# A change to a kernel

A Trainium2 kernel in Tile. Each change is traced through the code before it is run; then its result is given, and at the end why.

## The inputs

From the reference program:

~~~python
D_MODEL = 1024
BATCH = 1
SEQ = 512
DEPTH = 2
GRID_W = 64
CTX_LEN = 256
EPS = 1e-6
CONV_W = 3
W_GROUP = D_MODEL // 4
MIX_WIDTH = 4 * W_GROUP
S5_CH = 16
S5_GROUPS = W_GROUP // S5_CH
S5_STATE = 64
HY_ORDER = 2
HY_BANDS = 16
HY_EMB = 1 + 2 * HY_BANDS
HY_HIDDEN = 64
HY_TARGET = 1e-2
HY_FAST_PCT = 0.3
HY_SLOW_PCT = 1.5
RET_HEADS = 4
RET_DK = W_GROUP // RET_HEADS
RET_DV = W_GROUP // RET_HEADS
RET_CHUNK = 128
RET_ROPE_BASE = 10000.0
RET_DECAY_MIN_EXP = 5.0
RET_DECAY_MAX_EXP = 12.0
MLA_HEADS = 4
MLA_NOPE = 64
MLA_ROPE = 32
MLA_V = W_GROUP // MLA_HEADS
MLA_Q_RANK = 192
MLA_KV_RANK = 128
MLA_QK = MLA_NOPE + MLA_ROPE
Q_BLOCK = 128
ROPE_BASE = 10000.0
D_FF = 2816
OFF_HY = W_GROUP
OFF_RET = OFF_HY + 3 * W_GROUP
OFF_MLA = OFF_RET + 4 * W_GROUP
IN_WIDTH = OFF_MLA + MLA_Q_RANK + MLA_KV_RANK + MLA_ROPE
kernel_name = 'hybrid_parallel_heads_dit_block'
~~~

The reference program's inputs, by name, type and shape:

~~~text
x: float32 [1, 512, 1024]
c: float32 [1, 1024]
ctx: float32 [1, 256, 1024]
c_ctx: float32 [1024]
ada_w: float32 [2, 1024, 6144]
ada_b: float32 [2, 6144]
norm_g: float32 [2, 4, 1024]
w_in: float32 [2, 1024, 2400]
w_out: float32 [2, 1024, 1024]
s5_lam_re: float32 [2, 2, 16, 64]
s5_lam_im: float32 [2, 2, 16, 64]
s5_log_dt: float32 [2, 2, 16]
s5_b_re: float32 [2, 2, 16, 64, 16]
s5_b_im: float32 [2, 2, 16, 64, 16]
s5_c_re: float32 [2, 2, 16, 16, 64]
s5_c_im: float32 [2, 2, 16, 16, 64]
s5_d: float32 [2, 256]
s5_glu_w: float32 [2, 256, 256]
s5_glu_b: float32 [2, 256]
hy_conv_w: float32 [2, 3, 768]
hy_conv_b: float32 [2, 768]
hy_w1: float32 [2, 33, 64]
hy_b1: float32 [2, 64]
hy_w2: float32 [2, 64, 64]
hy_b2: float32 [2, 64]
hy_w3: float32 [2, 64, 1024]
hy_freq: float32 [2, 64]
hy_deltas: float32 [2, 1024]
hy_bias: float32 [2, 2, 256]
ret_decay_exp: float32 [2, 2, 4]
ret_gn_g: float32 [2, 256]
mla_q_norm_g: float32 [2, 192]
mla_kv_norm_g: float32 [2, 128]
mla_w_uq: float32 [2, 192, 384]
mla_w_ukv: float32 [2, 128, 512]
ffn_w_up: float32 [2, 1024, 5632]
ffn_conv_w: float32 [2, 3, 5632]
ffn_conv_b: float32 [2, 5632]
ffn_w_down: float32 [2, 2816, 1024]
~~~

## The kernel

This version passes the check below. Parts that the changes do not touch are left out, as marked.

~~~python
import math
from contextlib import ExitStack, contextmanager
import numpy as np
import concourse.bass as bass
import concourse.tile as tile
from concourse import mybir
from concourse._compat import with_exitstack
F32 = mybir.dt.float32
F32R = mybir.dt.float32r
I32 = mybir.dt.int32
AF = mybir.ActivationFunctionType
ALU = mybir.AluOpType
AX = mybir.AxisListType
PSUM = bass.MemoryType.PSUM
DRAM = bass.MemoryType.DRAM
L = 2
D = 1024
NC, NL = 256, 512
NT = NC + NL
KD = D // 128
DFF = 2816
NFF = DFF // 128
EPS = 1e-6
NCH = NT // 8
MAGIC = 12582912.0
TWO_PI = 6.283185
INV_2PI = 1.0 / (2.0 * math.pi)
CW1, CW2, CW3 = 6.28125, 0.0019350051879882812, 3.019916050561773e-07
R2 = math.sqrt(0.5)
FFG = [4, 2, 4, 4, 4, 4]
WPRIO = 300
W_ADA, W_H, W_A, W_A2, W_B = 1, 5, (2, 2), (1, 1), (2, 2)
W_PREP, W_SPEC, ORDER = 5, 3, ("rs", "sr")
JOBS = ("grmh", "hrmg")
REUSE = "pool"
QUEUES = "ssssassssp"
W_START = "xaxaxapasapasaaa"
TLS = False
W_FF = 1
N_OPEN = (3, 3)
NMM = 4
def _c(a):
    return np.ascontiguousarray(a, dtype=np.float32)
def _dft_tables(n):
    n2 = 2 * n
    R = n2 // 128
# ... lines 47 to 50 left out
    alt = (-1.0) ** np.arange(128)
    lo = q < 64
    w0 = 2 * np.pi * (R * q) * t1 / n2
    w4 = 2 * np.pi * (R * (q - 64) + h) * t1 / n2
    cA0 = np.where(lo, np.cos(w0), 0.0)
    cA4 = np.where(lo, 0.0, np.cos(w4))
    sA0 = np.where(lo, -np.sin(w0), 0.0)
    sA0[:, 0] = alt
    sA4 = np.where(lo, 0.0, -np.sin(w4))
    nyq = cA0.copy()
    nyq[:, 0] = alt
# ... lines 62 to 83 left out
def _consts():
# ... lines 85 to 108 left out
    out["rrope"] = np.stack([np.concatenate([c, c, c, c]), np.concatenate([-s, s, -s, s])], 1)
    row = np.repeat(np.arange(NL // 64), 64).astype(f)
    col = np.tile(np.arange(64), NL // 64).astype(f)
    ifr = (f(10000.0) ** (-np.arange(8, dtype=f) / f(8))).astype(f)
    ang = np.concatenate([row[:, None] * ifr, col[:, None] * ifr], -1)
    c, s = np.cos(ang).T, np.sin(ang).T
    out["mrope"] = np.stack([np.concatenate([c, c] * 4), np.concatenate([-s, s] * 4)], 1)
# ... lines 116 to 118 left out
    out["rzeta"] = np.stack([127 - p, p], 1)
    return {"k_" + k: _c(v) for k, v in out.items()}
def _pt(v):
    v = np.asarray(v)
    n = v.shape[-1] // 128
    return np.moveaxis(v.reshape(v.shape[:-1] + (n, 128)), -1, 0)
def _wtiles(w, nk):
    l, k, n = w.shape
    return _c(w.reshape(l, nk, 128, n // 128, 128).transpose(0, 3, 2, 1, 4))
def _layout(inp):
    inp = {k: np.asarray(v) for k, v in inp.items()}
    o = {}
    xall = np.concatenate([inp["ctx"][0], inp["x"][0]], axis=0)
    o["x"] = _c(xall.T.reshape(KD, 128, NT).transpose(1, 0, 2))
    o["c"] = _c(np.stack([inp["c"][0], inp["c_ctx"]], -1).reshape(KD, 128, 2).transpose(1, 0, 2))
    aw = inp["ada_w"]
    o["ada_w"] = _c(aw[0].reshape(KD, 128, 3, 2, 1024).transpose(2, 0, 3, 1, 4))
    o["ada_t"] = _c(aw[1].T.reshape(48, 128, D))
    o["c_row"] = _c(np.stack([inp["c"][0], inp["c_ctx"]]))
    o["ada_b"] = _c(_pt(inp["ada_b"]))
    o["norm_g"] = _c(_pt(inp["norm_g"]))
    w = inp["w_in"]
    m0 = 2048
    kr = np.arange(m0 + 320, m0 + 352)
    cols = np.concatenate([np.arange(0, 2048), np.arange(m0, m0 + 192), kr, kr[16:], kr[:16],
                           np.arange(m0 + 192, m0 + 320)])
    o["w_in"] = _wtiles(w[:, :, cols], KD)
    wv = w[:, :, 1536:1792].reshape(L, 2, 4, 128, 256)
    o["w_v"] = _c(wv.transpose(0, 1, 3, 2, 4).reshape(L, 2, 128, 1024))
    o["w_out"] = _wtiles(inp["w_out"], KD)
    wu = inp["ffn_w_up"]
# ... lines 150 to 153 left out
    for g in FFG:
        blocks.append(wd[:, t0:t0 + g].transpose(0, 2, 3, 1, 4).reshape(L, 128, KD * g * 128))
        t0 += g
    o["w_down"] = _c(np.concatenate(blocks, -1))
    fv = np.concatenate([inp["ffn_conv_w"], inp["ffn_conv_b"][:, None]], 1)
    o["ffn_v"] = _c(_pt(fv.reshape(L, 4, 2 * DFF)).transpose(0, 1, 3, 2))
    hv = np.concatenate([inp["hy_conv_w"], inp["hy_conv_b"][:, None]], 1)
    o["hy_v"] = _c(_pt(hv).transpose(0, 1, 3, 2))
    o["vec256"] = _c(_pt(np.stack([inp["s5_d"], inp["s5_glu_b"], inp["ret_gn_g"]], 1)))
    qn = np.zeros((L, 3, 128), np.float32)
    qn[:, 0] = inp["mla_q_norm_g"][:, :128]
    qn[:, 1, :64] = inp["mla_q_norm_g"][:, 128:]
    qn[:, 2] = inp["mla_kv_norm_g"]
    o["mla_g"] = _c(qn.transpose(2, 0, 1))
    wq = inp["mla_w_uq"].reshape(L, 192, 4, 96)
    nope = wq[..., :64].reshape(L, 192, 256)
# ... lines 170 to 177 left out
    def dup(v):
        v = v.transpose(3, 0, 1, 2)
        return np.concatenate([v, v], 0).reshape(128, L, 32)
    def pair(v):
        v = v.reshape(L, 2, 8, 2, 64).transpose(3, 4, 0, 1, 2)
        return v.reshape(128, L, 16)
# ... lines 184 to 199 left out
FILL, W_T = (8, 17), 1
@with_exitstack
def tile_kernel(ctx, tc, I, out, dbg=None, upto=None):
    nc = tc.nc
    act, dve, pe, pool, sp = nc.scalar, nc.vector, nc.tensor, nc.gpsimd, nc.sync
    qa, qs, qv, qb, qy, qh, qc, qm, qw, qp = [dict(s=sp, a=act, p=pool)[c] for c in QUEUES]
    names = [0]
    def nm(s):
        names[0] += 1
        return f"{s}_{names[0]}"
    def new(p, shape, tag, dt=F32, **kw):
        return p.tile(list(shape), dt, tag=tag, name=nm(tag), **kw)
    def mkpool(name, **kw):
        return tc.tile_pool(name=nm(name), bufs=1, reuse_waits=REUSE, **kw)
    def tap(name, ap, a, b, k=None):
        if dbg is not None and name in dbg:
            d = dbg[name] if k is None else dbg[name][:, k]
            sp.dma_start(d[..., a:b], ap)
    con = ctx.enter_context(tc.tile_pool(name="con", bufs=1))
    dr = ctx.enter_context(tc.tile_pool(name="dr", bufs=1, space=DRAM))
    wp = ctx.enter_context(tc.tile_pool(name="wp", bufs=1))
    hp = ctx.enter_context(tc.tile_pool(name="hp", bufs=1))
    psp = ctx.enter_context(tc.tile_pool(name="psp", bufs=1, space=PSUM))
    def mm_ps():
        return new(psp, [128, 512], "mm", bufs=NMM)
    def sm_ps():
        return new(psp, [128, 512], "sm", bufs=8 - NMM)
    def st_tile(dt=F32):
        return new(wp, [128, NT], "st", dt, bufs=4)
    def cload(name, shape):
        t = new(con, shape, "c_" + name)
        late_loads.append((t, I[name]))
        return t
    late_loads = []
    ident = cload("k_ident", [128, 128])
# ... lines 235 to 250 left out
    ng = cload("norm_g", [128, L, 4, KD])
    adab = cload("ada_b", [128, L, 48])
# ... lines 253 to 256 left out
    OFF, LEN = (0, NC), (NC, NL)
    SUBS = {0: [(0, 0)], 1: [(1, 0), (1, 256)]}
    def load_raw(src, n=1024):
        raw = new(wp, [128, 1024], "wr", bufs=3)
        qw.dma_start(raw[:, :n], src)
        return raw
    def split_w(raw, hi, lo):
        act.copy(hi, raw)
        dve.tensor_tensor(lo, raw, hi.bitcast(F32), ALU.subtract)
    def load_w(src):
        with tc.high_priority(offset=WPRIO):
            raw = load_raw(src)
            hi = new(wp, [128, 1024], "wh", F32R, bufs=3)
            lo = new(wp, [128, 1024], "wl", F32R, bufs=3)
            split_w(raw, hi, lo)
        return hi, lo
    def blk(w, n=128):
        return lambda k: (w[0][:, k * n:(k + 1) * n], w[1][:, k * n:(k + 1) * n])
    def passes(W, ks):
        n = len(ks)
        for i, k in enumerate(ks):
            wh, wl = W(k)
            yield wh, k, 0, i == 0, False
            yield wh, k, 1, False, False
            yield wl, k, 0, False, i == n - 1
    def dense(W, X, ks, segs, fine=False, outs=None):
        if outs is None:
            outs = {s: mm_ps()[:, :LEN[s]] for s in segs}
# ... lines 285 to 294 left out
    class Job:
        def __init__(self, W, X, ks, segs, room):
            self.a, self.room, self.outs = (W, X, ks), room, {1: mm_ps()}
            self.todo = [x for s in segs for x in SUBS[s]]
        def part(self, s, h):
            W, X, ks = self.a
            if s not in self.outs:
                self.outs[s] = self.room()
            for w, k, j, f, z in passes(W, ks):
                pe.matmul(self.outs[s][:, h:h + 256], w, X(k, s, j)[:, h:h + 256], start=f, stop=z)
            self.todo.remove((s, h))
        def rest(self):
            while self.todo:
                self.part(*self.todo[0])
            return self.outs
    def ctx_room():
        b = []
        def room():
            if not b:
                ps = mm_ps()
                b.extend((ps[:, 256:], ps[:, :256]))
            return b.pop()
        return room
    opened = {}
    def open_jobs(keys, srcs, H, segs):
        room = ctx_room()
        for k, src in zip(keys, srcs):
            opened[k] = Job(blk(load_w(src)), of(H), range(KD), segs(k), room)
        subs = [x for s in (1, 0) for x in SUBS[s]]
        for x in subs[:-1] if any(0 in segs(k) for k in keys) else subs[:1]:
            for k in keys:
                opened[k].part(*x)
                yield
    def product(key, src, H, segs):
        if key in opened:
            return opened.pop(key).rest()
        return dense(blk(load_w(src)), of(H), range(KD), segs)
    def of(H):
        return lambda k, s, j: H[s][j][:, k]
    def split(hi, lo, src):
        act.copy(hi, src)
        dve.tensor_tensor(lo, src, hi.bitcast(F32), ALU.subtract)
    def rsqrt_cols(p, src, n):
        v = new(p, [128, n], "rq_v")
        y = new(p, [128, n], "rq_y")
        dve.tensor_scalar(v, src, EPS, None, ALU.add)
        pool.tensor_tensor(y, v, halves[:, :n], ALU.pow)
        return y
    def rs_rows(p, items, chunks, w=1):
        ps = sm_ps()
        n = len(chunks) * w
        for i, c in enumerate(chunks):
            for j, (ap, rhs) in enumerate(items):
                pe.matmul(ps[:, i * w:(i + 1) * w], ap[:, c * 128:(c + 1) * 128], rhs,
                          start=(j == 0), stop=(j == len(items) - 1))
        return rsqrt_cols(p, ps[:, :n], n)
    def rs_bcast(ps, rs, cols):
        for i, c in enumerate(cols):
            pe.transpose(ps[:, i * 128:(i + 1) * 128], rs[:, c:c + 1].to_broadcast([128, 128]), ident)
    def conv3(u, outs, vw, segs):
        for s in segs:
            ps, o, m = outs[s], OFF[s], LEN[s]
            act.activation(u[:, o:o + m], ps, AF.Identity, bias=vw[:, 3:4], scale=vw[:, 1:2])
            dve.scalar_tensor_tensor(u[:, o + 1:o + m], ps[:, 0:m - 1], vw[:, 0:1], u[:, o + 1:o + m], ALU.mult, ALU.add)
            dve.scalar_tensor_tensor(u[:, o:o + m - 1], ps[:, 1:m], vw[:, 2:3], u[:, o:o + m - 1], ALU.mult, ALU.add)
    def dtile(shape, tag):
        return new(dr, shape, tag)
# ... lines 362 to 373 left out
    def flush_loads():
        for t, src in late_loads:
            sp.dma_start(t, src)
        late_loads.clear()
    def ada_setup():
        c2 = new(con, [128, KD, 32], "ada_c")
        dve.memset(c2, 0.0)
        craw = cload("c", [128, KD, 2])
        flush_loads()
        act.activation(c2[:, :, 0:2], craw, AF.Silu)
        return c2
    mods = [(new(con, [128, 48, 2], f"mod{l}"), new(con, [128, 4, KD, 2], f"der{l}")) for l in range(L)]
    def ada(b):
        md, der = mods[0]
        ps = sm_ps()
        def load(k):
            raws = []
            for h in range(2):
                raw = new(wp, [128, 1024], "wr" if early and h else "ar", bufs=3)
                qa.dma_start(raw, I["ada_w"][b, k, h])
                raws.append(raw)
            return raws
        early, ahead = b == 0, []
        if early:
            ahead = [load(k) for k in range(3)]
            yield
        for k in range(KD):
            raws = ahead.pop(0) if early else load(k)
            for h in range(2):
                for j in range(2):
                    q = 32 * (2 * h + j)
                    pe.matmul(ps[q:q + 32], c2[:, k], raws[h][:, j * 512:(j + 1) * 512], start=(k == 0), stop=(k == KD - 1))
            if early and k + 3 < KD:
                ahead.append(load(k + 3))
            yield
        row = new(wp, [128, 512], "ar", bufs=3)
        act.copy(row, ps)
        pt = sm_ps()
        for i in range(4):
            pe.transpose(pt[:, i * 128:(i + 1) * 128], row[:, i * 128:(i + 1) * 128], ident)
        for r in range(2):
            v = md[:, 16 * b:16 * b + 16, r].rearrange("p (j i) -> p i j", i=4)
            s = pt.rearrange("p (i j x) -> p i j x", i=4, x=32)[:, :, :, r]
            dve.tensor_tensor(v, s, adab[:, 0, 16 * b:16 * b + 16].rearrange("p (j i) -> p i j", i=4), ALU.add)
        ada_gains(0, b, 2)
        yield
    def ada_gains(l, b, nr):
        md, der = mods[l]
        md, der = md[:, :, :nr], der[:, :, :, :nr]
        gb = lambda i: ng[:, l, i].unsqueeze(2).to_broadcast([128, KD, nr])
        if b == 0:
            dve.scalar_tensor_tensor(der[:, 0], md[:, 8:16], 1.0, gb(0), ALU.add, ALU.mult)
        elif b == 1:
            dve.tensor_tensor(der[:, 1], md[:, 16:24], gb(1), ALU.mult)
        else:
            dve.scalar_tensor_tensor(der[:, 2], md[:, 32:40], 1.0, gb(2), ALU.add, ALU.mult)
            dve.tensor_tensor(der[:, 3], md[:, 40:48], gb(3), ALU.mult)
    def ada_rows(p, bs):
        md = mods[1][0]
        cb = [new(p, [128, D], f"c_bc{v}") for v in range(2 if 0 in bs else 1)]
        for v, t in enumerate(cb):
            sp.dma_start(t, I["c_row"][v:v + 1].to_broadcast([128, D]))
            act.activation(t, t, AF.Silu)
        jobs = [(m, r) for b in bs for m in range(16 * b, 16 * b + 16) for r in ((0,) if b else (1, 0))]
        def load(m):
            w = new(p, [128, D], "ada_w", bufs=4)
            qa.dma_start(w, I["ada_t"][m])
            return w
        W = {m: load(m) for m, _ in jobs[:2]}
        for i, (m, r) in enumerate(jobs):
            nxt = jobs[min(i + 2, len(jobs) - 1)][0]
            if nxt not in W:
                W[nxt] = load(nxt)
            t = new(p, [128, D], "ada_v")
            dve.tensor_tensor_reduce(t, W[m], cb[r], 1.0, 0.0, ALU.mult, ALU.add, md[:, m, r:r + 1])
            if i % 2:
                yield
        for b in bs:
            nr = 1 if b else 2
            for r in range(nr):
                v = md[:, 16 * b:16 * b + 16, r]
                dve.tensor_tensor(v, v, adab[:, 1, 16 * b:16 * b + 16], ALU.add)
            ada_gains(1, b, nr)
    def reduce_turns(p, lam, n, tag):
# ... lines 458 to 470 left out
    fl = lambda ap: ap.rearrange("p a b -> p (a b)")
    def sincos(ang, k, out_):
        dve.tensor_scalar(ang[:, 1], ang[:, 0], 0.25, None, ALU.add)
        dve.tensor_scalar(k, ang, MAGIC, MAGIC, ALU.add, ALU.subtract)
        dve.tensor_tensor(ang, ang, k, ALU.subtract)
        act.activation(out_, ang, AF.Sin, scale=TWO_PI)
    def s5_prep(l, p):
# ... lines 478 to 500 left out
        A = [(trig[:, 1, 256 * w:256 * w + 256], trig[:, 0, 256 * w:256 * w + 256]) for w in range(2)]
        ar, ai = A[0]
# ... lines 503 to 528 left out
        for h in range(2):
            for d in (1, 0):
                g = slice(16 * d + 8 * h, 16 * d + 8 * h + 8)
                BC = new(p, [128, 4, 8, 16], "q_BC")
# ... lines 533 to 542 left out
                PB = new(p, [128, 8, 8, 16], "q_PB")
# ... lines 544 to 595 left out
        for d in range(2):
            for h in range(2):
# ... lines 598 to 610 left out
                yield
    def planes(al, z, R, room=None):
        tt = dve.tensor_tensor
        pl = lambda: al("pl", [128, 2, 256])
# ... lines 615 to 643 left out
    def hy_spectra(l, p, n, nmx, dst):
        R = 2 * n // 128
# ... lines 646 to 655 left out
        def sine(ps, b, o):
            t = new(p, [64, 2, n], "y_kk")
            a, k = t[:, 0], t[:, 1]
            dve.tensor_scalar(a, ps, b, hs[:, 2:3], ALU.add, ALU.mult)
            dve.tensor_scalar(k, a, INV_2PI, MAGIC, ALU.mult, ALU.add)
            dve.tensor_scalar(k, k, MAGIC, None, ALU.subtract)
            for cw in (CW1, CW2, CW3):
                dve.scalar_tensor_tensor(a, k, -cw, a, ALU.mult, ALU.add)
            dve.tensor_scalar(a, a, 3.141592, -3.141592, ALU.min, ALU.max)
            act.activation(o, a, AF.Sin)
        h1 = new(p, [64, n], "y_win")
        h2 = new(p, [64, n], "y_S")
        hh = new(p, [128, n], "y_h2", F32R)
        ps = sm_ps()
# ... lines 670 to 672 left out
        ps = sm_ps()
# ... lines 674 to 678 left out
        for o in range(2):
# ... lines 680 to 717 left out
            S = new(p, [128, T2, 256], "y_S")
# ... lines 719 to 723 left out
            for cl in range(R // 2):
# ... lines 725 to 727 left out
                B = lambda i: tb[:, i * 128:(i + 1) * 128]
# ... lines 729 to 750 left out
    def long_conv(p, z, n, nmx, K, o, tg):
        R = 2 * n // 128
        zo = z
        def al(nm_, shape):
            if nm_ == "pl" and tg["ri"] is None:
                return st_tile()[:, :512].rearrange("p (a b) -> p a b", a=2)
            return new(p, shape, tg["u" if nm_ == "pl" else "o"], bufs=2)
        def pair():
            t = new(p, [128, 2, 2, 256], tg["pr"]) if tg["pr"] else \
                new(wp, [128, 1024], "wr", bufs=3).rearrange("p (x a b) -> p x a b", x=2, a=2)
            return t[:, 0], t[:, 1]
        gp = planes(al, z, R)
        Y = []
        def back(cl, B, ri):
            RE, IM = ri[:, 0], ri[:, 1]
            ps = sm_ps()
            f = ((4, RE, 5, IM), (6, RE, 7, IM)) if cl == 0 else ((3, RE, 5, IM), (4, RE, 3, IM))
            for dst, (b0, x0, b1, x1) in zip((ps[:, :256], ps[:, 256:]), f):
                pe.matmul(dst, B(b0), x0, start=True, stop=False)
                pe.matmul(dst, B(b1), x1, start=False, stop=True)
            y = new(p, [128, 2, 256], tg["y"], bufs=tg["ny"])
            act.copy(fl(y), ps)
            Y.append(y)
        pend = None
        for cl in range(R // 2):
            tb = new(wp, [128, 1024], "ar", bufs=3)
            qh.dma_start(tb, I["k_tab" + nmx][cl])
            B = lambda i, tb=tb: tb[:, i * 128:(i + 1) * 128]
# ... lines 779 to 781 left out
            P, Q = pl[:, 0], pl[:, 1]
# ... lines 783 to 802 left out
        if R == 4:
            A, B = Y
# ... lines 805 to 811 left out
        E, O = new(p, [128, 256], tg["o"], bufs=2), new(p, [128, 256], tg["o"], bufs=2)
# ... lines 813 to 829 left out
    def hyena(l, p, put, s, tg):
        n, t0, nmx = LEN[s], OFF[s], "cl"[s]
        K = hy_K[l] if s else hy_Kc
# ... lines 833 to 855 left out
        for i in range(2):
# ... lines 857 to 863 left out
            yield
    def s5_in(l, inproj):
        for i in range(2):
            o = inproj(i, (1, 0), True)
            t = st_tile().rearrange("p (j n) -> p j n", j=8)
            tv = t.rearrange("p j n -> p n j")
            act.copy(tv[:, 32:96], o[1].rearrange("p (n j) -> p n j", j=8))
            act.copy(tv[:, 0:32], o[0].rearrange("p (n j) -> p n j", j=8))
            u = s5_u[l][128 * i:128 * i + 128]
            qs.dma_start(u[:, :, 0:96], t)
            qs.dma_start(u[:, :, 96:128], t[:, :, 0:32])
    def s5_run(l, p, put, segs, busy=lambda: False):
# ... lines 876 to 878 left out
        U = new(p, [128, 16, 128], "A_U")
        T = new(p, [128, 16, 128], "A_T")
# ... lines 881 to 884 left out
        def states(qt, d):
            SB = new(p, [128, 4, 128], "A_SB", bufs=2)
            qc.dma_start(fl(SB), s5_SB[l][d][:, 512 * qt:512 * qt + 512])
            CA = new(p, [128, 4, 128], "A_CA", bufs=2)
# ... lines 889 to 901 left out
            GT = new(p, [128, 2, 2, 192], "A_GT", bufs=2)
            HS = new(p, [128, 2, 2, 192], "A_HS", bufs=2)
            G, t, S = GT[:, 0], GT[:, 1], HS[:, 1]
            H = HS[:, 0].rearrange("p r (e n) -> p r e n", e=2)
# ... lines 906 to 921 left out
        def outputs(qt, d, CA, H):
# ... lines 923 to 940 left out
            Y = out_["Y"]
# ... lines 942 to 984 left out
    def ret_gamma(p):
        e = new(p, [128, 16], "g_e")
        sp.dma_start(e, I["rdec"])
        lg = new(con, [128, 2, 16], "lgam")
        t = [new(p, [128, 16], f"g_{i}") for i in range(5)]
        x, z, z2, s, m = t
        act.activation(x, e, AF.Exp, scale=-math.log(2.0))
        dve.tensor_scalar(z, x, -1.0, 2.0, ALU.mult, ALU.add)
        dve.reciprocal(z, z)
        dve.tensor_tensor(z, z, x, ALU.mult)
        dve.tensor_tensor(z2, z, z, ALU.mult)
        dve.memset(s, 1.0 / 15)
        for k in (13, 11, 9, 7, 5, 3, 1):
            dve.tensor_tensor(s, s, z2, ALU.mult)
            dve.tensor_scalar(s, s, 1.0 / k, None, ALU.add)
        dve.scalar_tensor_tensor(s, s, -2.0, z, ALU.mult, ALU.mult)
        dve.tensor_scalar(z, x, -1.0, 1.0, ALU.mult, ALU.add)
        act.activation(z, z, AF.Ln)
        dve.tensor_scalar(m, x, 0.5, None, ALU.is_gt)
        dve.tensor_tensor(z, z, m, ALU.mult)
        dve.tensor_scalar(m, m, -1.0, 1.0, ALU.mult, ALU.add)
        dve.tensor_tensor(s, s, m, ALU.mult)
        dve.tensor_tensor(lg[:, 0], s, z, ALU.add)
        dve.tensor_scalar(lg[:, 1], lg[:, 0], -1.0, None, ALU.mult)
        return lg
    def ret_rope(t, rr):
        sw = st_tile()[:, :NL]
        for b in range(4):
            act.copy(sw[32 * b:32 * b + 32], t[32 * (b ^ 1):32 * (b ^ 1) + 32, NC:])
        dve.tensor_tensor(sw, sw, rr[:, 1], ALU.mult)
        dve.tensor_tensor(t[:, NC:], t[:, NC:], rr[:, 0], ALU.mult)
        dve.tensor_tensor(t[:, NC:], t[:, NC:], sw, ALU.add)
# ... lines 1017 to 1043 left out
        slot = lambda c: c if c else 6
# ... lines 1045 to 1138 left out
    def mla(l, p, segs, busy=lambda: False):
        full = 0 in segs
        s0 = 0 if full else NC
        def lent(shape, alt, dt=F32):
            if alt == "st":
                return st_tile(dt)
            if alt in ("wr", "ar"):
                return new(wp, shape, alt, bufs=3)
            return new(p, shape, alt, dt, bufs=2)
        P = []
# ... lines 1149 to 1153 left out
        P = [P[1], P[2], P[0]]
# ... lines 1155 to 1166 left out
        def scale(t, r, g, rs, c0, z):
            for b in range(z, NT, 512):
                m = min(512, NT - b)
                ps = sm_ps()
                rs_bcast(ps, rs, range(b // 128 - c0, (b + m) // 128 - c0))
                dve.scalar_tensor_tensor(t[:r, b:b + m], t[:r, b:b + m], g, ps[:r, :m], ALU.mult, ALU.mult)
# ... lines 1173 to 1182 left out
        for J2 in range(3):
            ps = sm_ps()
            for j in range(2):
                J = 2 * J2 + j
# ... lines 1187 to 1197 left out
        def qproj(m, s):
            ps = mm_ps()[:, :LEN[s]]
            c = slice(128 * m, 128 * m + 128)
            cs = slice(OFF[s], OFF[s] + LEN[s])
            pe.matmul(ps, wq[0][:, c], P[0][:, cs], start=True, stop=False)
            pe.matmul(ps, wq[1][:, c], P[1][0:64, cs], start=False, stop=True)
            return ps
        def kproj(pr, s):
            ps = mm_ps()[:, :LEN[s]]
            pe.matmul(ps, wk[:, 128 * pr:128 * pr + 128], kn[:, OFF[s]:OFF[s] + LEN[s]], start=True, stop=True)
            return ps
# ... lines 1209 to 1221 left out
    def mla_heads(l, p, put, segs, pre):
# ... lines 1223 to 1225 left out
        def hilo(dst, rows, cs, ps, src):
            act.copy(dst[0][rows, cs], ps[src])
            dve.tensor_tensor(dst[1][rows, cs], ps[src], dst[0].bitcast(F32)[rows, cs], ALU.subtract)
        def score(ps, a, b):
            pe.matmul(ps, a[0], b[0], start=True, stop=False)
            pe.matmul(ps, a[0], b[1], start=False, stop=False)
            pe.matmul(ps, a[1], b[0], start=False, stop=True)
        def operands(pr):
            QK = []
            for h in (2 * pr, 2 * pr + 1):
                Q = [new(p, [96, NT], t, F32R, bufs=2) for t in ("B_Q", "B_R")]
                K = [new(wp, [96, NT], t, F32R, bufs=3) for t in ("wh", "wl")]
# ... lines 1238 to 1253 left out
        def scores(QK, s, c):
            cs = slice(OFF[s] + 128 * c, OFF[s] + 128 * c + 128)
            long, short = [None, None], None
            for hh in range(2):
                Q, K = QK[hh]
# ... lines 1259 to 1277 left out
        def exps(s, nm):
            Ps = []
            for parts, mx in nm:
                P = new(p, [128, NT], "B_p", bufs=4)
# ... lines 1282 to 1291 left out
        def turned(s, Ps):
            Ts = []
            for P in Ps:
                T = new(p, [128, NT], "B_p", bufs=4)
                for a, b in ((0, 512), (512, NT)) if s else ((0, NC),):
                    ps = sm_ps()
                    for j in range(a, b, 128):
                        pe.transpose(ps[:, j - a:j - a + 128], P[:, j:j + 128], ident)
                    (dve.tensor_copy if a else act.copy)(T[:, a:b], ps[:, :b - a])
                Ts.append(T)
            return Ts
        acc = {}
        def values(pr, s, c, Ts):
            if c == 0:
                acc[s] = sm_ps()
            nj = 6 if s else 2
            for J in range(nj):
                for hh in range(2):
                    pe.matmul(acc[s][64 * hh:64 * hh + 64, 128 * c:128 * c + 128], vt[:, J, 2 * pr + hh],
                              Ts[hh][:, 128 * J:128 * J + 128], start=(J == 0), stop=(J == nj - 1))
            if c == LEN[s] // 128 - 1:
                o = new(p, [128, 512], "B_o", bufs=2)
                act.copy(o[:, :LEN[s]], acc[s][:, :LEN[s]])
                put("catm", pr, s, o[:, :LEN[s]])
        for pr in range(2):
            QK = yield from operands(pr)
# ... lines 1318 to 1334 left out
    class Rms:
        def __init__(self, p, n=KD):
            self.p, self.ps, self.k, self.n = p, sm_ps(), 0, n
        def feed(self, sq):
            for i in range(sq.shape[1]):
                q = 32 * (self.k % 4)
                pe.matmul(self.ps[q:q + 32, :256], ones32, sq[:, i], start=(self.k < 4), stop=(self.k >= self.n - 4))
                self.k += 1
        def done(self):
            r = 32 * min(self.n, 4)
            row = new(con, [128, 256], "n_row", bufs=2)
            act.copy(row[:r], self.ps[:r, :256])
            yield
            pc = sm_ps()
            for i in range(2):
                pe.matmul(pc[:, i:i + 1], row[:r, i * 128:(i + 1) * 128], ones[:r, 0:1], start=True, stop=True)
            rs = rsqrt_cols(self.p, pc[:, :2], 2)
            yield
            ps = sm_ps()
            rs_bcast(ps, rs, range(2))
            return ps[:, :256]
    def add_up(acc, sq):
        dve.tensor_tensor(acc, acc, sq, ALU.add)
    def norm_sums(p, x, t):
        rms = Rms(p)
        n = t[0].shape[1]
        for i in range(KD // n):
            act.activation(t[i], x[:, n * i:n * i + n], AF.Square)
            rms.feed(t[i])
        return (yield from rms.done())
    def norm_h(x, rb, H, l, which, s, h, t):
        md, der = mods[l]
        r = 1 if s == 0 else 0
        hh, hl = (z[:, :, h:h + 256] for z in H[s])
        for k in range(KD):
            sh, g = md[:, 24 * which + k, r:r + 1], der[:, 2 * which, k, r:r + 1]
            dve.scalar_tensor_tensor(t[:, k], x[:, k], g, rb, ALU.mult, ALU.mult)
            if k % 4 == 3:
                act.activation(t[:, k], t[:, k], AF.Identity, bias=sh)
                act.copy(hh[:, k], t[:, k])
                pool.tensor_tensor(hl[:, k], t[:, k], hh.bitcast(F32)[:, k], ALU.subtract)
                continue
            act.activation(hh[:, k], t[:, k], AF.Identity, bias=sh)
            dve.scalar_tensor_tensor(hl[:, k], t[:, k], sh, hh.bitcast(F32)[:, k], ALU.add, ALU.subtract)
    def norm_half(t, H, which, s, h, i):
        md, der = mods[0]
        r = 1 if s == 0 else 0
        q = slice(h, h + 256)
        sh = md[:, 24 * which + 4 * i:24 * which + 4 * i + 4, r]
        g = der[:, 2 * which, 4 * i:4 * i + 4, r]
        hh, hl = H[s]
        ks = slice(4 * i, 4 * i + 4)
        for k in range(4):
            if k % 2:
                dve.tensor_scalar(t[:, k], t[:, k], g[:, k:k + 1], sh[:, k:k + 1], ALU.mult, ALU.add)
            else:
                act.activation(t[:, k], t[:, k], AF.Identity, bias=sh[:, k:k + 1], scale=g[:, k:k + 1])
        act.copy(hh[:, ks, q], t)
        dve.tensor_tensor(hl[:, ks, q], t, hh.bitcast(F32)[:, ks, q], ALU.subtract)
    def finish(p, x, y, rms, last, l, which, s, h, scaled, save, nxt):
        der = mods[l][1]
        r = 1 if s == 0 else 0
        rms.feed(last)
        rb = yield from rms.done()
        g = der[:, 1 + 2 * which, :, r]
        r2 = nxt and Rms(p, 4)
        for k in range(0, KD, 2):
            ks = slice(k, k + 2)
            if scaled:
                dve.tensor_tensor(y[:, ks], y[:, ks], rb.unsqueeze(1).to_broadcast([128, 2, 256]), ALU.mult)
            else:
                for j in (k, k + 1):
                    dve.scalar_tensor_tensor(y[:, j], y[:, j], g[:, j:j + 1], rb, ALU.mult, ALU.mult)
            (pool, dve)[k // 2 % 2].tensor_tensor(x[:, ks], x[:, ks], y[:, ks], ALU.add)
            if nxt:
                act.activation(y[:, ks], x[:, ks], AF.Square)
                if k in (2, 4):
                    add_up(y[:, 0:2], y[:, ks])
                    if k == 4:
                        r2.feed(y[:, 0:2])
            else:
                save(x, ks)
        if not nxt:
            return
        save(x, slice(0, KD))
        yield
        r2.feed(y[:, 6:8])
        rb = yield from r2.done()
        norm_h(x, rb, nxt[0], *nxt[1:], s, h, y)
    def htiles(segs):
        H = {}
        for s in segs:
            H[s] = tuple(new(hp, [128, KD, LEN[s]], f"H{s}{j}", F32R) for j in "hl")
        return H
    def run(g, n=None, pr=0):
        for _ in iter(int, 1) if n is None else range(n):
            try:
                if pr:
                    with tc.high_priority(offset=pr):
                        next(g)
                else:
                    next(g)
            except StopIteration:
                return False
        return True
    def now(g):
        while True:
            try:
                next(g)
            except StopIteration as e:
                return e.value
    live = []
    def step():
        live[:] = [g for g in live if run(g, 1)]
    def drain(*fill):
        while live:
            for g in fill:
                run(g, 1)
            step()
        run(fill[0])
    def weave(*gs):
        gs = list(gs)
        while gs:
            gs = [g for g in gs if run(*g)]
    lgam = None
    H = htiles((0, 1))
    for l in range(L):
        segs = (1, 0) if l == 0 else (1,)
        s0 = 0 if l == 0 else NC
        subs = [x for s in segs for x in SUBS[s]]
        def inproj(i, sg, fine=False):
            if i in opened:
                return opened.pop(i).rest()
            return dense(blk(load_w(fl(I["w_in"][l, i]))), of(H), range(KD), sg, fine)
        C = None
        Wo, outp, early_m = [], {}, set()
        KP, KR = (4, 5, 0, 1, 6, 7), (2, 3)
        KI = {"cat5": 0, "cath": 2, "catr": 4, "catm": 6}
        early, filled = {}, set()
        def to_c(k, s, ap):
            nonlocal C
            if C is None:
                C = htiles(segs)
            filled.add((k, s))
            split(C[s][0][:, k], C[s][1][:, k], ap)
        def put(name, i, s, ap):
            a, b, k = OFF[s], OFF[s] + LEN[s], KI[name] + i
            tap(f"{name}_{l}", ap, a, b, i)
            if left:
                sp.dma_start(cat_d[l][k][:, a:b], ap)
                early.setdefault(k, []).append(s)
            else:
                to_c(k, s, ap)
        def collect():
            for k in sorted(early):
                t = st_tile()
                a = OFF[min(early[k])]
                b = max(OFF[s] + LEN[s] for s in early[k])
                sp.dma_start(t[:, a:b], cat_d[l][k][:, a:b])
                for s in early[k]:
                    to_c(k, s, t[:, OFF[s]:OFF[s] + LEN[s]])
                yield
        def more():
            for b in (1, 2):
                yield from ada(b)
        if l == 0:
            ga = more()
        with ExitStack() as base, ExitStack() as esl, ExitStack() as esr:
# ... lines 1503 to 1507 left out
            if l == 0:
                psx = esl.enter_context(mkpool("spec"))
                pq = esr.enter_context(mkpool("prep", side="right"))
                def spectra():
                    yield from hy_spectra(0, psx, NC, "c", hy_Kc)
                    yield from hy_spectra(0, psx, NL, "l", hy_K[0])
                prep, spec = s5_prep(0, pq), spectra()
                bg = (prep, spec)
                with mkpool("start", side="right") as px:
                    g0 = ada(0)
                    X = []
                    for i, (s, h) in enumerate(subs):
                        x = new(px, [128, KD, 256], "x", bufs=3)
                        for k in range(0, KD, 4):
                            sp.dma_start(x[:, k:k + 4], I["x"][:, k:k + 4, OFF[s] + h:OFF[s] + h + 256])
                        X.append(x)
                        if i == 0:
                            c2 = ada_setup()
                            run(g0, 1)
                    def xnorm(x):
                        t = [new(px, [128, 2, 256], "t", bufs=2) for _ in range(4)]
                        rb = now(norm_sums(px, x, t))
                        for k in range(0, KD, 4):
                            dve.tensor_tensor(x[:, k:k + 4], x[:, k:k + 4], rb.unsqueeze(1).to_broadcast([128, 4, 256]), ALU.mult)
                    xs = list(X)
                    for w in W_START:
                        if w == "a":
                            run(g0, 1)
                        elif w == "x":
                            xnorm(xs.pop(0))
                        else:
                            run(bg[w == "s"], 1)
                    while run(g0, 1):
                        pass
                    for (s, h), x in zip(subs, X):
                        for i in range(2):
                            norm_half(x[:, 4 * i:4 * i + 4], H, 0, s, h, i)
                    sp.dma_start(rr, I["k_rrope"])
                    lgam = ret_gamma(px)
            s5_in(l, inproj)
            def ip_hyena(i):
                u = st_tile()
                conv3(u, inproj(2 + i, segs), hyv[:, l, i], segs)
                qv.dma_start(pd[l][2 + i][:, s0:], u[:, s0:])
            def ip_copy(i, sg, fn=None, scale=None):
                o, t = inproj(i, sg), st_tile()
                for s in sg:
                    d = t[:, OFF[s]:OFF[s] + LEN[s]]
                    if fn is None:
                        act.activation(d, o[s], AF.Copy, scale=scale or 1.0)
                    else:
                        act.activation(d, o[s], fn)
                return t
            def ip_save(i, sg, **kw):
                t = ip_copy(i, sg, **kw)
                z = OFF[min(sg)]
                qs.dma_start(pd[l][i][:, z:], t[:, z:])
            def ip_rope(i, sg, scale):
                t = ip_copy(i, sg, scale=scale)
                ret_rope(t, rr)
                z = OFF[min(sg)]
                qv.dma_start(pd[l][i][:, z:], t[:, z:])
            def ip_v():
                W = [load_w(I["w_v"][l, i]) for i in range(2)]
                for J in range(6):
                    ps = mm_ps()[:, :256]
                    s, c = (0, 128 * J) if J < 2 else (1, 128 * J - 256)
                    hx, lx = (H[s][j][:, :, c:c + 128] for j in range(2))
                    for k in range(KD):
                        kk = slice((k % 4) * 256, (k % 4) * 256 + 256)
                        wh, wl = (w[:, kk] for w in W[k // 4])
                        pe.matmul(ps, hx[:, k], wh, start=(k == 0), stop=False)
                        pe.matmul(ps, hx[:, k], wl, start=False, stop=False)
                        pe.matmul(ps, lx[:, k], wh, start=False, stop=(k == KD - 1))
                    t = st_tile()[:, :256]
                    act.copy(t, ps)
                    qs.dma_start(vd[l][:, J], t)
            both = (1, 0)
            J = {
# ... lines 1587 to 1594 left out
            def chain_a(p):
                for c in ORDER[l]:
                    if c == "s":
                        yield from s5_run(l, p, put, segs)
                    else:
                        while not (have("r") and have("g")):
                            yield
                        yield from ret(l, p, put, segs)
                while spec or not have("h"):
                    yield
                if l == 0:
                    yield from hyena(l, p, put, 0, dict(v="A_U", x1=None, o="A_CA", y="A_SB", ny=2, kt="A_GT", u="A_HS", ri=None, pr=None))
            def chain_h(p):
                while not have("h"):
                    yield
                yield from hyena(l, p, put, 1, dict(v="h_v", x1="h_x", o="h_o", y="h_y", ny=4, kt="h_kt", u="h_u",
                                                    ri="h_ri", nri=2, pr="h_pr"))
            def chain_b(p):
                pre = yield from mla(l, p, segs, lambda: left)
                yield from mla_heads(l, p, put, segs, pre)
                if l == 0:
                    stage[0] = 1
                    yield from hyena(l, p, put, 1, dict(v="B_v", x1=None, o="B_o", y="B_p", ny=4, kt="B_Q", u="B_R", ri=None, pr=None))
            stage = [0]
            gA = gB = gC = gH = gT = None
            def early_out():
# ... lines 1621 to 1623 left out
                for m, (s, h) in [(m, x) for x in subs for m in range(2)] + [(2, subs[0])]:
# ... lines 1625 to 1628 left out
                    for i, (w, k, j, f, z) in enumerate(passes(blk(Wo[m]), KP)):
                        pe.matmul(d, w, C[s][j][:, k, h:h + 256], start=f and m % 2 == 0, stop=False)
                        if i in FILL:
                            yield
            def ahead():
                nonlocal prep, spec, ga, gA, gB, gC, gH, gT
                if prep and not run(prep, W_PREP):
# ... lines 1636 to 1670 left out
        if True:
            with mkpool("T") as p:
                W = []
# ... lines 1674 to 1682 left out
                H = {}
                for s, h in subs:
# ... lines 1685 to 1708 left out
                    if s not in H:
                        H.update(htiles((s,)))
                    def save(x, ks, t0=t0):
                        sp.dma_start(xs_d[:, ks, t0:t0 + 256], x[:, ks])
                        tap(f"x1_{l}", x, t0, t0 + 256)
# ... lines 1714 to 1716 left out
            with mkpool("F") as p:
                y = new(p, [128, KD, NT], "y")
                def prep1():
                    with mkpool("pm") as pq:
                        yield from ada_rows(pq, (0,))
                    with mkpool("ps") as pq:
                        yield from s5_prep(1, pq)
                    with mkpool("ph") as pq:
                        yield from hy_spectra(1, pq, NL, "l", hy_K[1])
                    with mkpool("pm") as pq:
                        yield from ada_rows(pq, (1, 2))
                g = prep1() if l == 0 else iter(())
                t0, off = 0, 0
                def down(gi, gn, mid, off):
                    w = gn * 128
                    per = 1024 // w
                    X = lambda k, s, j: mid[k][j][:, OFF[s]:OFF[s] + LEN[s]]
                    for m in range(KD):
                        if m % per == 0:
                            W = load_w(I["w_down"][l][:, off + m * w:off + (m + per) * w])
# ... lines 1737 to 1777 left out
                with mkpool("E") as p2:
                    W = []
# ... lines 1780 to 1790 left out
                    for s, h in subs:
# ... lines 1792 to 1813 left out
                        tap(f"y2_{l}", ys, tk, tk + 256)
                        def save(x, ks, tk=tk):
                            tap(f"x2_{l}", x, tk, tk + 256)
                            if l < L - 1:
                                sp.dma_start(xs_d[:, ks, tk:tk + 256], x[:, ks])
                            else:
                                sp.dma_start(out[:, ks, tk - NC:tk - NC + 256], x[:, ks])
# ... lines 1821 to 1824 left out
                    H = Hn
def _build(nc, arrays, dbg=None, upto=None):
    I = {k: nc.dram_tensor("in_" + k, v.shape, mybir.dt.from_np(v.dtype), kind="ExternalInput").ap() for k, v in arrays.items()}
    out = nc.dram_tensor("out_x", [128, KD, NL], F32, kind="ExternalOutput").ap()
    with tile.TileContext(nc, schedule_with_timeline_sim=TLS) as tc:
        tile_kernel(tc, I, out, dbg, upto)
def kernel(**inputs):
    import concourse.bacc as bacc
    from concourse.bass_utils import run_bass_kernel_spmd
    arrays = _layout(inputs)
    nc = bacc.Bacc("TRN2", target_bir_lowering=False, num_devices=1, dynamic_dma_scratch_size=4096)
    _build(nc, arrays)
    r = run_bass_kernel_spmd(nc, [{"in_" + k: v for k, v in arrays.items()}], core_ids=[0])
    o = r.results[0]["out_x"]
    return np.ascontiguousarray(o.transpose(2, 1, 0).reshape(1, NL, D))
~~~

## The check

Each version is built for the chip and then run in the instruction-level simulator with its race detector on. The run must end, and the outputs must be finite and agree with the reference within bounds. A version can fail by a data race, a semaphore race, a deadlock, NaN or inf, wrong values, a read of memory that it has not written, or a refusal by the build. The simulator fills memory that was never written with NaN and refuses most reads of bytes that still belong to an earlier tile. Tile gives a tile its slot at its first write; tiles of one tag take their slots in the order in which the code first writes them, while other ready work may be reordered; a deadlock over slots is found when the kernel is built. The race detector takes semaphore waits and drains, with what follows from them, as order. Queue order serves between TensorE's matmuls and transposes, except in the row-tile case below; on another engine it does not order a compute instruction's write after an earlier compute instruction's read, whatever the distance. It also counts as data races, when nothing orders them, two engines on one PSUM bank and 32-partition quadrant, reads included; two matmuls from different row tiles of one tiling mode into one bank and quadrant; and two Pool instructions in which different Q7 cores both read or both write the same 16 partitions, the cores being counted from each operand's start partition. A wait on an engine's compute instruction covers its earlier compute instructions. Most reads of SBUF or PSUM bytes last written under another tensor's name are refused, padding included.

## Change 1, to the kernel above

~~~diff
--- before.py
+++ after.py
@@ -34,7 +34,7 @@
 JOBS = ("grmh", "hrmg")
 REUSE = "pool"
 QUEUES = "ssssassssp"
-W_START = "xaxaxapasapasaaa"
+W_START = "xaxaxpasa"
 TLS = False
 W_FF = 1
 N_OPEN = (3, 3)
@@ -133,6 +133,8 @@
     o["c"] = _c(np.stack([inp["c"][0], inp["c_ctx"]], -1).reshape(KD, 128, 2).transpose(1, 0, 2))
     aw = inp["ada_w"]
     o["ada_w"] = _c(aw[0].reshape(KD, 128, 3, 2, 1024).transpose(2, 0, 3, 1, 4))
+    o["ada_h"] = _c(aw[0, :, :2048].reshape(KD, 128, 2, 2, 512).transpose(3, 0, 1, 2, 4).reshape(2, KD, 128, 1024))
+    o["ada_w"] = np.ascontiguousarray(o["ada_w"][1:])
     o["ada_t"] = _c(aw[1].T.reshape(48, 128, D))
     o["c_row"] = _c(np.stack([inp["c"][0], inp["c_ctx"]]))
     o["ada_b"] = _c(_pt(inp["ada_b"]))
@@ -386,25 +388,16 @@
     def ada(b):
         md, der = mods[0]
         ps = sm_ps()
-        def load(k):
+        for k in range(KD):
             raws = []
             for h in range(2):
-                raw = new(wp, [128, 1024], "wr" if early and h else "ar", bufs=3)
-                qa.dma_start(raw, I["ada_w"][b, k, h])
+                raw = new(wp, [128, 1024], "ar", bufs=3)
+                qa.dma_start(raw, I["ada_w"][b - 1, k, h])
                 raws.append(raw)
-            return raws
-        early, ahead = b == 0, []
-        if early:
-            ahead = [load(k) for k in range(3)]
-            yield
-        for k in range(KD):
-            raws = ahead.pop(0) if early else load(k)
             for h in range(2):
                 for j in range(2):
                     q = 32 * (2 * h + j)
                     pe.matmul(ps[q:q + 32], c2[:, k], raws[h][:, j * 512:(j + 1) * 512], start=(k == 0), stop=(k == KD - 1))
-            if early and k + 3 < KD:
-                ahead.append(load(k + 3))
             yield
         row = new(wp, [128, 512], "ar", bufs=3)
         act.copy(row, ps)
@@ -417,6 +410,42 @@
             dve.tensor_tensor(v, s, adab[:, 0, 16 * b:16 * b + 16].rearrange("p (j i) -> p i j", i=4), ALU.add)
         ada_gains(0, b, 2)
         yield
+    def ada_first():
+        md, der = mods[0]
+        jobs = [(ph, k) for ph in range(2) for k in range(KD)]
+        def load(i):
+            raw = new(wp, [128, 1024], "wr" if i % 2 else "ar", bufs=3)
+            qa.dma_start(raw, I["ada_h"][jobs[i]])
+            return raw
+        raws = [load(i) for i in range(6)]
+        yield
+        for i, (ph, k) in enumerate(jobs):
+            if k == 0:
+                ps = sm_ps()
+            w = raws.pop(0)
+            for q in range(4):
+                pe.matmul(ps[32 * q:32 * q + 32, :256], c2[:, k], w[:, 256 * q:256 * q + 256], start=(k == 0), stop=(k == KD - 1))
+            if i + 6 < len(jobs):
+                raws.append(load(i + 6))
+            if k < KD - 1:
+                if k % 2:
+                    yield
+                continue
+            row = new(wp, [128, 256], "ar", bufs=3)
+            act.copy(row, ps[:, :256])
+            pt = sm_ps()
+            for j in range(2):
+                pe.transpose(pt[:, j * 128:(j + 1) * 128], row[:, j * 128:(j + 1) * 128], ident)
+            v4 = lambda ap: ap.rearrange("p (h f a j) -> p f j h a", h=2, f=2, a=2)[:, ph]
+            for r in range(2):
+                s = pt[:, :256].rearrange("p (j h a x) -> p j h a x", j=2, h=2, a=2)[:, :, :, :, r]
+                v, ab = v4(md[:, 0:16, r]), v4(adab[:, 0, 0:16])
+                for j in range(2):
+                    dve.tensor_tensor(v[:, j], s[:, j], ab[:, j], ALU.add)
+            t = slice(4 * ph, 4 * ph + 4)
+            dve.scalar_tensor_tensor(der[:, 0, t], md[:, 8 + 4 * ph:12 + 4 * ph], 1.0,
+                                     ng[:, 0, 0, t].unsqueeze(2).to_broadcast([128, 4, 2]), ALU.add, ALU.mult)
+            yield
     def ada_gains(l, b, nr):
         md, der = mods[l]
         md, der = md[:, :, :nr], der[:, :, :, :nr]
@@ -1369,11 +1398,6 @@
         for k in range(KD):
             sh, g = md[:, 24 * which + k, r:r + 1], der[:, 2 * which, k, r:r + 1]
             dve.scalar_tensor_tensor(t[:, k], x[:, k], g, rb, ALU.mult, ALU.mult)
-            if k % 4 == 3:
-                act.activation(t[:, k], t[:, k], AF.Identity, bias=sh)
-                act.copy(hh[:, k], t[:, k])
-                pool.tensor_tensor(hl[:, k], t[:, k], hh.bitcast(F32)[:, k], ALU.subtract)
-                continue
             act.activation(hh[:, k], t[:, k], AF.Identity, bias=sh)
             dve.scalar_tensor_tensor(hl[:, k], t[:, k], sh, hh.bitcast(F32)[:, k], ALU.add, ALU.subtract)
     def norm_half(t, H, which, s, h, i):
@@ -1397,7 +1421,7 @@
         rms.feed(last)
         rb = yield from rms.done()
         g = der[:, 1 + 2 * which, :, r]
-        r2 = nxt and Rms(p, 4)
+        r2 = nxt and Rms(p, 2)
         for k in range(0, KD, 2):
             ks = slice(k, k + 2)
             if scaled:
@@ -1408,17 +1432,15 @@
             (pool, dve)[k // 2 % 2].tensor_tensor(x[:, ks], x[:, ks], y[:, ks], ALU.add)
             if nxt:
                 act.activation(y[:, ks], x[:, ks], AF.Square)
-                if k in (2, 4):
+                if k:
                     add_up(y[:, 0:2], y[:, ks])
-                    if k == 4:
-                        r2.feed(y[:, 0:2])
             else:
                 save(x, ks)
         if not nxt:
             return
         save(x, slice(0, KD))
         yield
-        r2.feed(y[:, 6:8])
+        r2.feed(y[:, 0:2])
         rb = yield from r2.done()
         norm_h(x, rb, nxt[0], *nxt[1:], s, h, y)
     def htiles(segs):
@@ -1514,7 +1536,7 @@
                 prep, spec = s5_prep(0, pq), spectra()
                 bg = (prep, spec)
                 with mkpool("start", side="right") as px:
-                    g0 = ada(0)
+                    g0 = ada_first()
                     X = []
                     for i, (s, h) in enumerate(subs):
                         x = new(px, [128, KD, 256], "x", bufs=3)
@@ -1537,14 +1559,30 @@
                             xnorm(xs.pop(0))
                         else:
                             run(bg[w == "s"], 1)
-                    while run(g0, 1):
-                        pass
-                    for (s, h), x in zip(subs, X):
-                        for i in range(2):
+                    def normed(i):
+                        for (s, h), x in zip(subs, X):
                             norm_half(x[:, 4 * i:4 * i + 4], H, 0, s, h, i)
+                    normed(0)
+                    ws = [load_w(fl(I["w_in"][0, i])) for i in range(2)]
+                    room = ctx_room()
+                    first = [{1: mm_ps(), 0: room()} for _ in ws]
+                    def half(i, f):
+                        ks = range(4 * f, 4 * f + 4)
+                        for s, h in subs:
+                            for w, k, j, a, z in passes(blk(ws[i]), ks):
+                                pe.matmul(first[i][s][:, h:h + 256], w, of(H)(k, s, j)[:, h:h + 256],
+                                          start=a and f == 0, stop=z and f == 1)
+                            yield
+                    for i in range(2):
+                        for _ in half(i, 0):
+                            run(g0, 1)
+                    run(g0)
+                    normed(1)
+                    for i in range(2):
+                        now(half(i, 1))
                     sp.dma_start(rr, I["k_rrope"])
                     lgam = ret_gamma(px)
-            s5_in(l, inproj)
+            s5_in(l, (lambda i, *_: first[i]) if l == 0 else inproj)
             def ip_hyena(i):
                 u = st_tile()
                 conv3(u, inproj(2 + i, segs), hyv[:, l, i], segs)
~~~

### Trace

1. The hunks, in order.
- `W_START` becomes "xaxaxpasa": three x, four a, one p, one s.
- `_layout`: new `ada_h` of (2, KD, 128, 1024); `ada_w` loses block 0.
- `ada(b)`: both raws use tag "ar", index `b - 1`, with no early path.
- `ada_first`: 16 jobs, loads alternating "ar" and "wr" (3 slots each) six ahead, `ps` and `pt` from tag "sm" (8-4 = 4 slots), `row` from "ar".
- `norm_h`: the Pool branch is dropped.
- `finish`: `Rms(p, 2)`, fed once.
- Start block: `normed`, two `load_w`, three "mm" banks in `first`, `half`, and `s5_in` fed from `first`.

2. Is the `ada_h` layout matched? The reshape gives [k, p, h, f, 512], and the transpose puts f first, so raw columns are h*512 + c. In `w[:, 256 * q:256 * q + 256]`, q = 2h + a, and c = 256a + 128j + lane. The mod column is 8h + 4f + 2a + j, which is exactly `"p (h f a j) -> p f j h a"`. `pt` column is 128j + 32q + x, which is `(j h a x)`. Slices `v[:, j]` and `s[:, j]` are both [128, 2, 2]. This closes. Indices 8+4ph to 12+4ph are scale columns written in phase ph, so the gains read what that phase wrote.

3. `ada(b)` runs for b = 1, 2 through `more()`, so `b - 1` is 0 or 1, inside the remaining two blocks. Each k takes two "ar" tiles of three, both read by that k's matmuls, and `row` comes after all of them. No slot is held by a later reader.

4. `Rms(p, 2)`: feeds have k = 0 and 1, quadrants 0 and 32. `start=(k < 4)` and `stop=(k >= -2)` hold for both. `done` uses r = 64 rows and `ones[:64]`. Only written rows are read. The sums: y[0:2] gathers k = 2, 4, 6 through `if k:`, so all eight squares are present. `norm_h` without the branch uses the path other k already took; `hl` = t + sh - hh. These close.

5. Generator count. The `i == 0` trip runs `ada_first` to its first yield: loads 0 to 5 issued. Four a's then reach the yields after i = 1, 3, 5, 7, so phase 0 ends before `normed(0)`. The `der` columns for tiles 0 to 3 have been written by then.

6. Can `row` get its slot at i = 7? Loads: even i in "ar", odd in "wr". At i = 0, load 6 is issued; at i = 3, load 9; at i = 6, load 12; at i = 7, load 13. Only then comes `row = new(wp, [128, 256], "ar", bufs=3)` with `act.copy(row, ps[:, :256])`. The "ar" sequence in code order is 0, 2, 4, 6, 8, 10, 12, row. All of 8, 10 and 12 are first written before `row`, which fills three slots. Their readers are the matmuls of i = 8, 10, 12, all later in the code. So `row` needs the matmuls of i = 8 to have finished.

7. Could the scheduler simply run those matmuls ahead? Their inputs, `c2` and load 8, do not depend on `row`. Their output is the second `ps`, made at `if k == 0: ps = sm_ps()` for i = 8, tag "sm". Before it in the code stands `pt = sm_ps()`, first written by `pe.transpose(pt[...], row[...], ident)`. Tiles of one tag are first written in code order, so the second `ps` may not be written before `pt`. `pt` needs `row`.

8. The cycle is therefore: copy into `row` waits for the slot of load 8; load 8 is released by the matmuls of i = 8; those write the second `ps`, behind `pt` in tag "sm"; `pt` is written from `row`. More free "sm" slots do not help, since order, not room, holds `ps`. The removed code avoided it: `if early and k + 3 < KD` left no load ahead when its `row` came. In phase 1, at i = 15, no load is ahead, so only phase 0 is caught.

9. "wr" beside it: loads 9, 11, 13 hold its three slots when `load_w` asks for raw 0, which waits for the matmul of i = 9, later in code. That matmul writes the already opened second `ps` and depends on no `load_w` tile. Taken alone this closes; it hangs only behind step 8.

10. PSUM accumulation in `half`. Subs are (1,0), (1,256), (0,0). In f = 0 each opens with `start=a and f == 0`. Within `first[0][1]`, the start at h = 256 clears the written bits of the whole 2 KiB bank, columns 0 to 255 included, as the PSUM page of the Trainium skill states. In f = 1 the first matmul at h = 0 has start False, finds clear bits and overwrites the k = 0..3 sum. The same happens to `first[1][1]`, and to the context half of i = 0, whose bank is shared with i = 1 through `ctx_room`. On a chip those columns would lose half their contraction: finite, wrong numbers, with no error.

11. "mm" slots: A, context bank, B: three of four, first written in code order; `s5_in` reads them. `lambda i, *_: first[i]` takes the extra arguments. Closed.

12. Ranking. Step 8 is met when the kernel is built and does not depend on a schedule. Step 10 is certain too, but shows only in a run. The forecast is a deadlock over slots at the first `row` of `ada_first`; were the build to get past it, the fault of step 10 would follow.

Verdict before the run: it deadlocks (chance of passing: 3 in 100).

### Result

The version deadlocked.

~~~text
DeadlockException: Deadlock detected!
Tile ar_170_416 (needed by I-417, InstTensorCopy from kernel.py::435) is waiting for a slot of tag 'ar' of pool 'wp' (bufs=3); all of that tag's slots are held by ar_133_298, ar_157_373, ar_168_408.
Tile wr_172_444 (needed by I-445, InstDMACopy from kernel.py::263) is waiting for a slot of tag 'wr' of pool 'wp' (bufs=3); all of that tag's slots are held by wr_134_304, wr_158_379, wr_169_414.
Tile q_BC_211_794 (needed by I-795, InstDMACopy from kernel.py::562) is waiting for a slot of tag 'q_BC' of pool 'prep_97' (bufs=1); all of that tag's slots are held by q_BC_196_738.
Tile f_s_320_1274 (needed by I-1275, InstDMACopy from kernel.py::716) is waiting for a slot of tag 'f_s' of pool 'spec_96' (bufs=1); all of that tag's slots are held by f_s_221_829.
Tile y_bb_332_1307 (needed by I-1308, InstDMACopy from kernel.py::744) is waiting for a slot of tag 'y_bb' of pool 'spec_96' (bufs=1); all of that tag's slots are held by y_bb_267_1037.
Tile y_hs_362_1461 (needed by I-1462, InstDMACopy from kernel.py::677) is waiting for a slot of tag 'y_hs' of pool 'spec_96' (bufs=1); all of that tag's slots are held by y_hs_159_381.
Tile y_nt_363_1463 (needed by I-1464, InstDMACopy from kernel.py::679) is waiting for a slot of tag 'y_nt' of pool 'spec_96' (bufs=1); all of that tag's slots are held by y_nt_160_383.
Tile y_w12_364_1465 (needed by I-1466, InstDMACopy from kernel.py::681) is waiting for a slot of tag 'y_w12' of pool 'spec_96' (bufs=1); all of that tag's slots are held by y_w12_161_385.
Tile q_PB_206_771 (needed by I-774, InstTensorTensor from kernel.py::589) is waiting for a slot of tag 'q_PB' of pool 'prep_97' (bufs=1); all of that tag's slots are held by q_PB_200_749.
Tile y_win_224_834 (needed by I-835, InstActivation from kernel.py::722) is waiting for a slot of tag 'y_win' of pool 'spec_96' (bufs=1); all of that tag's slots are held by y_win_163_390.
[cut]
~~~

## Why change 1 failed

Another version passed the same check. Against the failing version:

~~~diff
--- before.py
+++ after.py
@@ -34,7 +34,7 @@
 JOBS = ("grmh", "hrmg")
 REUSE = "pool"
 QUEUES = "ssssassssp"
-W_START = "xaxaxpasa"
+W_START = "xaxaxapasa"
 TLS = False
 W_FF = 1
 N_OPEN = (3, 3)
@@ -417,7 +417,7 @@
             raw = new(wp, [128, 1024], "wr" if i % 2 else "ar", bufs=3)
             qa.dma_start(raw, I["ada_h"][jobs[i]])
             return raw
-        raws = [load(i) for i in range(6)]
+        raws = [load(i) for i in range(4)]
         yield
         for i, (ph, k) in enumerate(jobs):
             if k == 0:
@@ -425,8 +425,8 @@
             w = raws.pop(0)
             for q in range(4):
                 pe.matmul(ps[32 * q:32 * q + 32, :256], c2[:, k], w[:, 256 * q:256 * q + 256], start=(k == 0), stop=(k == KD - 1))
-            if i + 6 < len(jobs):
-                raws.append(load(i + 6))
+            if i + 4 < len(jobs):
+                raws.append(load(i + 4))
             if k < KD - 1:
                 if k % 2:
                     yield
@@ -1563,7 +1563,12 @@
                         for (s, h), x in zip(subs, X):
                             norm_half(x[:, 4 * i:4 * i + 4], H, 0, s, h, i)
                     normed(0)
-                    ws = [load_w(fl(I["w_in"][0, i])) for i in range(2)]
+                    ws = []
+                    for i in range(2):
+                        raw = load_raw(fl(I["w_in"][0, i]))
+                        hi, lo = new(wp, [128, 1024], "wh", F32R, bufs=3), new(wp, [128, 1024], "wl", F32R, bufs=3)
+                        split_w(raw, hi, lo)
+                        ws.append((hi, lo))
                     room = ctx_room()
                     first = [{1: mm_ps(), 0: room()} for _ in ws]
                     def half(i, f):
@@ -1571,7 +1576,8 @@
                         for s, h in subs:
                             for w, k, j, a, z in passes(blk(ws[i]), ks):
                                 pe.matmul(first[i][s][:, h:h + 256], w, of(H)(k, s, j)[:, h:h + 256],
-                                          start=a and f == 0, stop=z and f == 1)
+                                          start=a and f == 0 and (h == 0 if s else i == 0),
+                                          stop=z and f == 1 and (h == 256 if s else i == 1))
                             yield
                     for i in range(2):
                         for _ in half(i, 0):
~~~

The message blocks the copy into `ar_170_416`, which is `row` in `act.copy(row, ps[:, :256])`. The names fit the fourth "a": the "ar" tiles ar_133, ar_157 and ar_168 are loads 8, 10 and 12. With `raws = [load(i) for i in range(6)]` and `if i + 6 < len(jobs)`, job 7 has already issued loads up to 13. The even loads of phase 1 therefore fill all three "ar" slots before `row`.

Those slots come free only through the matmuls of jobs 8, 10 and 12. These write the second `ps`, a tile of tag "sm" that stands in the code behind `pt = sm_ps()`. `pt` is first written by `pe.transpose` from `row`. The deciding rule is the checker's: tiles of one tag are first written in code order. So `row` waits for load 8, load 8 for the second `ps`, that for `pt`, and `pt` for `row`. That the order of "sm" closes the loop is the code's reading; the message lists slots only. The "wr" wait (loads 9, 11, 13 hold it) and the other waits listed are likely downstream.

`range(4)` and `i + 4` cure it: at job 7 only loads up to 11 exist, so "ar" holds 8 and 10, and `row` takes the third slot.

On a chip. The build stops while the instructions are being ordered, so no program exists and nothing reaches a chip.

The trace in hindsight. The forecast was right. Steps 6 to 8 decided it: the slot count of loads 8, 10 and 12 against `row`, then the tag order of `pt` and the second `ps`. No deciding step rested on left-out lines.

The result confirms the three "ar" holders, and that "wr" is full when `load_w` asks, as step 9 counted. Step 9's view that "wr" alone would close was not run separately.

The second fault of step 10 was not run either, since the build stopped first. By the Trainium skill's PSUM page a start clears the written bits of the whole bank in its quadrants, so it stands. The passing version does not have it: `start=a and f == 0 and (h == 0 if s else i == 0)` leaves one start per bank.

To carry over. When a prefetch is carried across a phase boundary, count the slots of its tag at the boundary's own tile of that tag, and check whether the readers that free those slots write a tile of another tag that must come after one derived from it.
